# A change to a kernel

A Trainium2 kernel in Tile for eight cores. Each change is traced through the code before it is run; then its result is given, and at the end why.

## The inputs

From the reference program:

~~~python
D_MODEL = 1024
BATCH = 1
SEQ = 256
DEPTH = 2
ATTN_HEADS = 8
ATTN_HEAD_DIM = 64
ATTN_WIDTH = ATTN_HEADS * ATTN_HEAD_DIM
POOL_WINDOWS = (2, 4, 8, 16)
POOL_GROUPS = len(POOL_WINDOWS)
POOL_GROUP_DIM = 64
POOL_WIDTH = POOL_GROUPS * POOL_GROUP_DIM
SSM_GROUPS = 16
SSM_GROUP_DIM = 16
SSM_STATE = 64
SSM_WIDTH = SSM_GROUPS * SSM_GROUP_DIM
MIX_WIDTH = ATTN_WIDTH + POOL_WIDTH + SSM_WIDTH
Q_BLOCK = 128
Q_OFF = 0
K_OFF = Q_OFF + ATTN_WIDTH
V_OFF = K_OFF + ATTN_WIDTH
F_OFF = V_OFF + ATTN_WIDTH
P_OFF = F_OFF + ATTN_HEADS
S_OFF = P_OFF + POOL_WIDTH
N_IN = S_OFF + SSM_WIDTH
FFN_DIM = 2816
N_EXPERTS = 8
TOP_K = 2
EXPERT_DIM = 3584
N_DENSE = (DEPTH + 1) // 2
N_MOE = DEPTH // 2
RMS_EPS = 1e-6
DT_MIN = 1e-3
DT_MAX = 1e-1
NEG_INF = -1e30
kernel_name = "hybrid_fox_pool_s5_moe_trunk"
~~~

The reference program's inputs, by name, type and shape, before any split over the cores:

~~~text
x: bfloat16 [1, 256, 1024]
norm_mix_pre: bfloat16 [2, 1024]
norm_mix_post: bfloat16 [2, 1024]
norm_ffn_pre: bfloat16 [2, 1024]
norm_ffn_post: bfloat16 [2, 1024]
w_in: bfloat16 [2, 1024, 2056]
b_forget: bfloat16 [2, 8]
pool_w: bfloat16 [2, 4, 64, 64]
pool_scale: bfloat16 [2, 256]
ssm_a_re: bfloat16 [2, 16, 64]
ssm_a_im: bfloat16 [2, 16, 64]
ssm_b_re: bfloat16 [2, 16, 64, 16]
ssm_b_im: bfloat16 [2, 16, 64, 16]
ssm_c_re: bfloat16 [2, 16, 16, 64]
ssm_c_im: bfloat16 [2, 16, 16, 64]
ssm_d: bfloat16 [2, 16, 16]
ssm_log_dt: bfloat16 [2, 16]
ssm_w_glu: bfloat16 [2, 256, 256]
ssm_b_glu: bfloat16 [2, 256]
branch_norm_attn: bfloat16 [2, 512]
branch_norm_pool: bfloat16 [2, 256]
branch_norm_ssm: bfloat16 [2, 256]
w_out: bfloat16 [2, 1024, 1024]
ffn_w_gate: bfloat16 [1, 1024, 2816]
ffn_w_up: bfloat16 [1, 1024, 2816]
ffn_w_down: bfloat16 [1, 2816, 1024]
moe_router: bfloat16 [1, 1024, 8]
moe_w_gate: bfloat16 [1, 8, 1024, 3584]
moe_w_up: bfloat16 [1, 8, 1024, 3584]
moe_w_down: bfloat16 [1, 8, 3584, 1024]
~~~

## The kernel

This version passes the check below. Parts that the changes do not touch are left out, as marked.

~~~python
from contextlib import ExitStack
import ml_dtypes
import numpy as np
import concourse.bass as bass
from concourse import mybir
from concourse.kernels.custom_comms.mesh import tile_mesh_alltoall_device
BF = mybir.dt.bfloat16
F16 = mybir.dt.float16
F32 = mybir.dt.float32
ACT = mybir.ActivationFunctionType
ALU = mybir.AluOpType
AX = mybir.AxisListType
GROUPS = [list(range(8))]
EIGHT = ("core_a", "core_b", "hbm")
PAIRS = ("core_a", "core_b")
EPS = 1e-6
MAGIC = 12582912.0
ET = mybir.EngineType
LNEXP = "natural_log_exp_and_others"
SYNC = mybir.DependencyInfo(mybir.DependencyClass.Sync, mybir.DependencyReason.DATA)
def input_shard_spec():
    return {
# ... lines 23 to 40 left out
def _const_bf16():
    p = np.arange(128)
    ident = np.eye(128)
    tri = (p[:, None] <= p[None, :]).astype(np.float64)
    mask = np.where(p[None, :] <= p[:, None], 0.0, -1e30)
    branch = np.where(p < 64, 0, np.where(p < 96, 1, 2))
    width = np.where(p < 64, 512.0, 256.0)
    bones = (branch[:, None] == branch[None, :]) / width[None, :]
    ones = np.ones((128, 128))
    return np.concatenate([ident, tri, ones, mask, bones, ones / 1024.0], axis=1).astype(ml_dtypes.bfloat16)
def _pool_tables():
    t = np.arange(256)
    out = []
    for w in (2, 4, 8, 16):
        cnt = np.minimum(t + 1.0, w)
        a = ((t[None, :] <= t[:, None]) & (t[None, :] > t[:, None] - w)) / cnt[:, None] - np.eye(256)
        at = a.T
        out.append(np.concatenate([at[:128, :], at[128:, 128:]], axis=1))
    return np.concatenate(out, axis=0).astype(np.float16)
def _core_tables():
    out = np.zeros((8, 128, 16), np.float32)
    for r in range(8):
        e = r // 2 * 2
        out[r, :, 0:e] = 1.0
        out[r, :, 8:8 + e + 1] = 1.0
    return out.reshape(8 * 128, 16)
def kernel(tc, ins, outs):
# ... lines 68 to 81 left out
    ):
        def psA():
            return pp.tile([128, 512], F32, tag="pa", bufs=4, name="pa")
        def psD():
            return pp.tile([128, 512], F32, tag="pd", bufs=4, name="pd")
        def four_banks(tag):
            return [pp.tile([128, 512], F32, tag=tag, bufs=4, name="bank") for _ in range(4)]
        def clear(t, eng):
            if eng is nc.vector:
                eng.memset(t[:], 0.0)
            else:
                eng.activation(out=t[:], in_=iota.unsqueeze(1).to_broadcast([128, 2, 256]), func=ACT.Copy, scale=0.0)
        class Carve:
            def __init__(self):
                self.t, self.off = ap.tile([128, 2944], F32, tag="S", name="scr"), 0
            def __call__(self, n, dtype):
                w = n if dtype == F32 else (n + 1) // 2
                w = (w + 7) // 8 * 8
                a = self.t[:, self.off:self.off + w]
                self.off += w
                assert self.off <= 2944, self.off
                return a if dtype == F32 else a.bitcast(dtype)
        in_flight, resume, wgu, wd, big = [], [], [], [], {}
        def bulk(dst, src):
            d = nc.sync.dma_start(out=dst, in_=src)
            if len(in_flight) >= 4:
                tc.add_manual_dep(d.ins, in_flight[-4].ins.name, SYNC, reason="few bulk loads in flight")
            if resume:
                tc.add_manual_dep(d.ins, resume.pop().ins.name, SYNC, reason="behind an exchange")
            in_flight.append(d)
        def win_pieces(w, l):
            src = ins["w_in"][l].rearrange("(k p) n -> p k n", p=128)
            yield w[:, :, 264:296], src[:, :, bass.ds(pid * 32 + 1800, 32)]
            yield w[:, :, 256:257], src[:, :, bass.ds(pid + 1536, 1)]
            for dst, off in ((128, pid * 64 + 1024), (192, (pid // 2) * 64 + 1544), (0, pid * 64), (64, pid * 64 + 512)):
                yield w[:, :, dst:dst + 64], src[:, :, bass.ds(off, 64)]
        def new_win():
            return wp.tile([128, 8, 512], BF, tag="win", name="win")
        def wout_pieces(l):
            w = big["wout"] = wp.tile([128, 8, 1024], BF, tag="wout", name="wout")
            src = ins["w_out"][l]
            for lo, hi, p0, p1 in ((0, 512, 0, 64), (512, 768, 64, 96), (768, 1024, 96, 128)):
                rows = src[lo:hi, :].rearrange("(r p) n -> p r n", p=p1 - p0)
                n = 128 // (p1 - p0)
                for h in range(0, 8, n):
                    yield w[p0:p1, h:h + n, :], rows[:, h:h + n, :]
        def ffn_pieces():
            ffn = wp.tile([128, 8704], BF, tag="ffnw", name="ffn")
# ... lines 130 to 140 left out
        def gu_pieces(c):
            pair = [wp.tile([128, 8, 512], BF, tag=f"{key}{c}", name=f"w{c}") for key in ("moe_w_gate", "moe_w_up")]
            wgu.append(pair)
            for w, key in zip(pair, ("moe_w_gate", "moe_w_up")):
                for e in range(2):
                    lo, hi = max(512 * c, 1792 * e), min(512 * (c + 1), 1792 * (e + 1))
                    if lo >= hi:
                        continue
                    src = ins[key][0, e].rearrange("(k p) n -> p k n", p=128)[:, :, lo - 1792 * e:hi - 1792 * e]
                    step = 2 if hi - lo == 512 else 4
                    for k in range(0, 8, step):
                        yield w[:, k:k + step, lo - 512 * c:hi - 512 * c], src[:, k:k + step, :]
        def wd_pieces(n, tag):
            src = ins["moe_w_down"][0].rearrange("e (k p) n -> p (e k) n", p=128)
            w = wp.tile([128, n, 1024], BF, tag=tag, name="wd")
            k0 = len(wd)
            wd.extend(w[:, k] for k in range(n))
            for k in range(n):
                yield w[:, k, :], src[:, k0 + k, :]
# ... lines 160 to 175 left out
        queue = all_pieces()
        def pump(n, after=None):
            if after is not None:
                resume.append(nc.scalar.copy(out=tick[0:after.shape[0]], in_=after))
            for _ in range(n):
                piece = next(queue, None)
                if piece is not None:
                    bulk(*piece)
        tick = cp.tile([128, 1], F32, name="tick")
        C0 = Carve()
        hall0 = ap.tile([128, 8, 256], F16, tag="h4", bufs=2, name="hall")
        first = ExitStack()
        def open_gather(hall):
            return tc.collective(replica_groups=GROUPS, shared_outs=[hall[:, 0:4, :], hall[:, 4:8, :]], sems=2)
        cc0 = first.enter_context(open_gather(hall0))
        xraw = C0(1024, BF)[0:32, :]
        nc.sync.dma_start(out=xraw, in_=ins["x"][0])
        pid = nc.partition_id()
        cb = cp.tile([128, 768], BF, name="cb")
        nc.scalar.dma_start(out=cb[:], in_=cb_d[:, :])
        prow = cp.tile([128, 128], BF, name="prow")
        nc.vector.memset(prow[:], 0.0)
        nc.scalar.dma_start(out=prow[0:16, :], in_=ins["norm_mix_pre"].rearrange("l (k p) -> (l k) p", p=128))
        sp = cp.tile([128, 2, 4], BF, name="sp")
        for g in range(2):
            nc.gpsimd.dma_start(out=sp[64 * g:64 * g + 64, :, 2:3], in_=ins["ssm_log_dt"][:, g:g + 1].partition_broadcast(64))
        nc.gpsimd.dma_start(out=sp[:, :, 3:4], in_=ins["b_forget"][:, :].partition_broadcast(128))
        win = new_win()
        for n, key in enumerate(("ssm_a_re", "ssm_a_im")):
            nc.sync.dma_start(out=sp[:, :, n:n + 1], in_=ins[key].rearrange("l g (p o) -> (g p) l o", o=1))
        win0 = list(win_pieces(win, 0))
        for dst, src in win0[:4]:
            nc.sync.dma_start(out=dst, in_=src)
        ci = cp.tile([128, 264], F32, name="ci")
        nc.scalar.dma_start(out=ci[:], in_=ci_d[:, :])
        identb, tri256, maskb = cb[:, 0:128], cb[:, 128:384], cb[:, 384:512]
        bones, ones1k = cb[:, 512:640], cb[:, 640:768]
        onesb = cb[:, 256:384]
        iota, iota1 = ci[:, 0:256], ci[:, 1:257]
        idh = cp.tile([128, 128], F16, name="idh")
        identh = idh[:]
        tab = wp.tile([128, 4096], F32, tag="tab", name="tab")
        wglu = tab[:, 0:2048].bitcast(BF).rearrange("p (l r n) -> p l r n", l=2, r=8)
        tab_at = [2048]
        def intab(n, dtype):
            w = n if dtype == F32 else n // 2
            a = tab[:, tab_at[0]:tab_at[0] + w]
            tab_at[0] += (w + 7) // 8 * 8
            assert tab_at[0] <= 4096
            return a if dtype == F32 else a.bitcast(dtype)
        braw = intab(128, BF).rearrange("p (l n h) -> p l n h", l=2, n=2)
        craw = intab(512, BF)[0:32].rearrange("p (l n h) -> p l n h", l=2, n=2)
        nc.vector.memset(braw, 0.0)
        nc.vector.memset(craw, 0.0)
        for n, sfx in enumerate(("re", "im")):
            for g in range(2):
                nc.gpsimd.dma_start(
                    out=braw[64 * g:64 * g + 64, :, n, 16 * g:16 * g + 16],
                    in_=ins["ssm_b_" + sfx][:, g].rearrange("l p h -> p l h"),
                )
        core = cp.tile([128, 16], F32, name="core")
        nc.sync.dma_start(out=core[:], in_=ce_d[bass.ds(pid * 128, 128), :])
        xT = ap.tile([128, 8, 32], F32, name="xT")
        for k in range(8):
            if k % 4 == 0:
                pt = pp.tile([128, 4, 32], BF, tag="pa", bufs=4, name="ptx")
# ... lines 242 to 244 left out
        epst = cp.tile([128, 1], F32, name="epst")
        nc.vector.memset(epst[:], EPS)
        par = cp.tile([128, 128], F32, name="par")
        def load_par(lo, hi):
            ptp = pp.tile([128, 128], BF, tag="pa", bufs=4, name="ptp")
            nc.tensor.transpose(ptp[:, 0:hi - lo], prow[lo:hi, :], identb[lo:hi, lo:hi])
            nc.vector.tensor_copy(out=par[:, lo:hi], in_=ptp[:, 0:hi - lo])
        def gvec(n, l):
            return par[:, n * 16 + l * 8:n * 16 + l * 8 + 8]
        nc.scalar.preload_act_table_set(LNEXP)
        load_par(0, 16)
        def stay_warm(n):
            t = psD()
            for _ in range(n):
                nc.tensor.matmul(t[:], identb, cb[:, 0:512], start=True, stop=True)
        def over_t(v):
            return v.unsqueeze(2).to_broadcast([v.shape[0], 8, 32])
        def over_k(v):
            return v.unsqueeze(1).to_broadcast([v.shape[0], 8, 32])
        def rstd_of(src3, lhsT, on_vector=False):
            sq = ap.tile([128, 8, 32], BF, tag="sq", bufs=2, name="sq")
            if on_vector:
                nc.vector.tensor_tensor(out=sq[:], in0=src3, in1=src3, op=ALU.mult)
            else:
                nc.scalar.activation(out=sq[:], in_=src3, func=ACT.Square)
            ss = psA()
            for k in range(8):
                nc.tensor.matmul(ss[:, 0:32], lhsT, sq[:, k, :], start=(k == 0), stop=(k == 7))
            r = ap.tile([128, 32], F32, tag="rstd", bufs=2, name="rstd")
            nc.scalar.activation(out=r[:], in_=ss[:, 0:32], func=ACT.Ln, bias=epst[:, 0:1])
            nc.scalar.activation(out=r[:], in_=r[:], func=ACT.Exp, scale=-0.5)
            return r
        def scaled(src3, g, r, dtype, name):
            t = ap.tile([128, 8, 32], F32, tag="xg", bufs=1, name="xg")
            nc.vector.tensor_tensor(out=t[:], in0=src3, in1=over_t(g), op=ALU.mult)
            o = ap.tile([128, 8, 32], dtype, tag=name, bufs=1, name=name)
            nc.vector.tensor_tensor(out=o[:], in0=t[:], in1=over_k(r[:]), op=ALU.mult)
            return o
        def prenorm_gather(n, l, n_pump):
            hall = ap.tile([128, 8, 256], F16, tag="h4", bufs=2, name="hall")
            with open_gather(hall) as cc:
                send_gather(cc, hall, n, l, n_pump)
            return hall[:]
        def send_gather(cc, hall, n, l, n_pump=0):
            r = rstd_of(xT[:], ones1k)
            stay_warm(10)
            t = ap.tile([128, 8, 32], F32, tag="xg", bufs=1, name="xg")
            nc.vector.tensor_tensor(out=t[:], in0=xT[:], in1=over_t(gvec(n, l)), op=ALU.mult)
            h = ap.tile([128, 8, 32], F16, tag="hown", bufs=1, name="hown")
            inc = []
            for i, ks in enumerate((slice(0, 4), slice(4, 8))):
                nc.vector.tensor_tensor(
                    out=h[:, ks, :], in0=t[:, ks, :], in1=r[:].unsqueeze(1).to_broadcast([128, 4, 32]), op=ALU.mult
                )
                inc.append(
                    cc.remote_dma_broadcast_einops(
                        hall[:, ks, :].rearrange("p k (r t) -> p k r t", r=8), h[:, ks, :], remote_sem=cc.sems[i], repeat="R p k t -> S p k R t"
                    )
                )
            if n_pump:
                pump(n_pump, h[:, 4, 0:1])
            for i, ks in enumerate((slice(0, 4), slice(4, 8))):
                cc.wait_inc(cc.sems[i], inc[i], acquire=[hall[:, ks, :]])
        def postnorm_add(f3, n, l, dst=None):
            r = rstd_of(f3, ones1k)
            stay_warm(4)
            t = scaled(f3, gvec(n, l), r, F32, "mf")
            nc.vector.tensor_tensor(out=xT[:] if dst is None else dst, in0=xT[:], in1=t[:], op=ALU.add)
        send_gather(cc0, hall0, 0, 0, -1)
        first.close()
        hT = hall0[:]
        for dst, src in win0[4:]:
# ... lines 317 to 324 left out
        sd = cp.tile([128, 4], BF, name="sd")
# ... lines 326 to 330 left out
        pw = cp.tile([64, 2, 32], BF, name="pw")
# ... lines 332 to 336 left out
        pump(16)
        TT = nc.vector.tensor_tensor
        spf = cp.tile([128, 2, 4], F32, name="spf")
        nc.vector.tensor_copy(out=spf[:], in_=sp[:])
        cs = intab(1024, F16).rearrange("p (l n t) -> p l n t", l=2, n=2)
        sv = cp.tile([128, 2, 16], F32, name="sv")
        def col(i, n=1):
            return sv[:, :, i:i + n]
        def ts(out, in0, a, b, op0, op1, eng=nc.vector):
            eng.tensor_scalar(out=out, in0=in0, scalar1=a, scalar2=b, op0=op0, op1=op1)
        are, aim = spf[:, :, 0:1], spf[:, :, 1:2]
        nc.scalar.activation(out=col(0), in_=spf[:, :, 2:3], func=ACT.Exp)
        TT(out=col(1), in0=are, in1=col(0), op=ALU.mult)
        TT(out=col(2), in0=aim, in1=col(0), op=ALU.mult)
# ... lines 351 to 353 left out
        TT(out=col(2), in0=col(2), in1=col(4), op=ALU.subtract)
        ts(col(11), col(2), 0.25, 0.0, ALU.add, ALU.add)
        ts(col(12), col(11), MAGIC, MAGIC, ALU.add, ALU.subtract)
        TT(out=col(11), in0=col(11), in1=col(12), op=ALU.subtract)
        two_pi = float(2 * np.pi * (1 - 1e-6))
        ph1 = wp.tile([128, 2, 2, 256], F32, tag="moe_w_gate6", name="ph1")
        ph = [C0(512, F32).rearrange("p (n t) -> p n t", n=2), ph1[:, 0]]
        rn = [C0(512, F32).rearrange("p (n t) -> p n t", n=2), ph1[:, 1]]
        def turns(l, eng):
            for n, shift in ((0, 0.25), (1, 0.0)):
                ts(ph[l][:, n, :], iota, sv[:, l, 2:3], shift, ALU.mult, ALU.add, eng)
            ts(rn[l], ph[l], MAGIC, MAGIC, ALU.add, ALU.subtract, eng)
            eng.tensor_tensor(out=ph[l], in0=ph[l], in1=rn[l], op=ALU.subtract)
        turns(0, nc.vector)
        turns(1, nc.gpsimd)
        for n, key in ((1, "norm_mix_post"), (2, "norm_ffn_pre"), (3, "norm_ffn_post")):
            nc.gpsimd.dma_start(out=prow[n * 16:(n + 1) * 16, :], in_=ins[key].rearrange("l (k p) -> (l k) p", p=128))
        for l in range(2):
            nc.gpsimd.dma_start(out=wglu[96:128, l], in_=ins["ssm_w_glu"][l].rearrange("(r p) n -> p r n", p=32))
        for key, off, w in (("branch_norm_attn", 0, 64), ("branch_norm_pool", 64, 32), ("branch_norm_ssm", 96, 32)):
            nc.gpsimd.dma_start(out=prow[64:80, off:off + w], in_=ins[key].rearrange("l (r p) -> (l r) p", p=w))
        bglu = intab(512, BF)[96:97].rearrange("p (l n) -> p l n", l=2)
        nc.gpsimd.dma_start(out=bglu, in_=ins["ssm_b_glu"][:, :].unsqueeze(0))
        router = cp.tile([128, 8, 10], BF, name="router")
        nc.gpsimd.dma_start(out=router[:, :, 0:8], in_=ins["moe_router"][0].rearrange("(k p) e -> p k e", p=128))
        nc.gpsimd.dma_start(
            out=router[:, :, 8:10], in_=ins["moe_router"][0].rearrange("(k p) e -> p k e", p=128)[:, :, bass.ds(pid // 2 * 2, 2)]
        )
# ... lines 382 to 385 left out
        def table_rest():
            TT(out=col(5), in0=col(3), in1=col(13), op=ALU.mult)
            TT(out=col(6), in0=col(3), in1=col(14), op=ALU.mult)
            TT(out=col(7), in0=are, in1=are, op=ALU.mult)
            TT(out=col(8), in0=aim, in1=aim, op=ALU.mult)
            ts(col(5), col(5), -1.0, 0.0, ALU.add, ALU.add)
            TT(out=col(7), in0=col(7), in1=col(8), op=ALU.add)
            TT(out=col(9), in0=col(6), in1=aim, op=ALU.mult)
            TT(out=col(8), in0=col(5), in1=are, op=ALU.mult)
            nc.vector.reciprocal(out=col(7), in_=col(7))
            TT(out=col(10), in0=col(5), in1=aim, op=ALU.mult)
            TT(out=col(8), in0=col(8), in1=col(9), op=ALU.add)
            TT(out=col(9), in0=col(6), in1=are, op=ALU.mult)
            TT(out=col(8), in0=col(8), in1=col(7), op=ALU.mult)
            TT(out=col(9), in0=col(9), in1=col(10), op=ALU.subtract)
            TT(out=col(9), in0=col(9), in1=col(7), op=ALU.mult)
        ptcs = {}
        def turn_c(l):
            ptcs[l] = pp.tile([128, 2, 32], BF, tag="pd", bufs=4, name="ptc")
            for n in range(2):
                nc.tensor.transpose(ptcs[l][:, n, :], craw[:, l, n, :], identb[0:32, 0:32])
        def scaled_c(l):
            ptc = ptcs[l]
            cr, cim = sv[:, l, 8:9], sv[:, l, 9:10]
            tmp = ctmp[:, l]
            for n in range(2):
                ts(tmp[:, n, :], ptc[:, 1 - n, :], cim, 0.0, ALU.mult, ALU.add)
            nc.vector.scalar_tensor_tensor(out=cT[:, l, 0, :], in0=ptc[:, 0, :], scalar=cr, in1=tmp[:, 0, :], op0=ALU.mult, op1=ALU.subtract)
            nc.vector.scalar_tensor_tensor(out=cT[:, l, 1, :], in0=ptc[:, 1, :], scalar=cr, in1=tmp[:, 1, :], op0=ALU.mult, op1=ALU.add)
            ts(cT[:, l, 2, :], cT[:, l, 1, :], -1.0, 0.0, ALU.mult, ALU.add)
            ts(cT[:, l, 1, :], cT[:, l, 0, :], -1.0, 0.0, ALU.mult, ALU.add)
        ctmp = intab(128, F32).rearrange("p (l n h) -> p l n h", l=2, n=2)
        bT = intab(512, BF)[0:32].rearrange("p (l n h) -> p l n h", l=2, n=2)
        cT = intab(192, F16).rearrange("p (l n h) -> p l n h", l=2, n=3)
        dd = cp.tile([32, 2, 32], BF, name="dd")
        sdf = cp.tile([128, 4], F32, name="sdf")
        for l in range(2):
            ptb = pp.tile([32, 2, 128], BF, tag="pa", bufs=4, name="ptb")
            for n in range(2):
                nc.tensor.transpose(ptb[:, n, :], braw[:, l, n, :], identb)
            nc.vector.tensor_copy(out=bT[:, l], in_=ptb)
        nc.gpsimd.tensor_copy(out=idh[:], in_=identb)
        def params_rest():
            nc.gpsimd.tensor_copy(out=sdf[0:32, 0:2], in_=sd[0:32, 0:2])
            nc.gpsimd.tensor_copy(out=sdf[64:96, 2:4], in_=sd[64:96, 2:4])
            for l in range(2):
                ts(dd[:, l, :], identb[0:32, 0:32], sdf[0:32, l:l + 1], 0.0, ALU.mult, ALU.add, nc.gpsimd)
        def mixer(l, hT, win, n_pump):
            def tok(k, b):
                return hT[:, k, 128 * b:128 * (b + 1)]
            C = Carve()
            mine = ap.tile([128, 256], F16, tag="mine", name="mine")
            uT = C(256, F16)[0:32]
            p_u, p_tok, p_qk = psA(), psA(), psA()
            for ks in (range(4), range(4, 8)):
                for k in ks:
                    nc.tensor.matmul(p_u[0:32, 0:256], win[:, k, 264:296], hT[:, k, :], start=(k == 0), stop=(k == 7))
                if ks[0]:
                    nc.vector.tensor_copy(out=uT, in_=p_u[0:32, 0:256])
                    if l == 0:
                        table_rest()
# ... lines 447 to 451 left out
                if ks[0]:
# ... lines 453 to 456 left out
                    if l == 0:
                        turn_c(0)
# ... lines 459 to 462 left out
            z = ap.tile([128, 2], F32, tag="z", name="z")
            za = ap.tile([128, 2], F32, tag="za", name="za")
# ... lines 465 to 467 left out
            nc.scalar.activation(out=za3, in_=fz, func=ACT.Abs, bias=bf)
            ts(zz3, fz, bf, -1.0, ALU.add, ALU.mult)
            nc.scalar.activation(out=za[:], in_=za[:], func=ACT.Exp, scale=-1.0)
            nc.scalar.activation(out=za[:], in_=za[:], func=ACT.Ln, bias=1.0)
            vp = C(256, F16).rearrange("p (b n) -> p b n", b=2)
            nc.scalar.activation(out=vp, in_=tokv[:, :, 0:128], func=ACT.Copy)
            buh = C(512, F16).rearrange("p (n t) -> p n t", n=2)
            nc.scalar.activation(out=buh, in_=bu, func=ACT.Copy)
            zs = ap.tile([128, 2, 2], F32, tag="zs", name="zs")
            zh = ap.tile([128, 2], F16, tag="zh", name="zh")
            nc.vector.scalar_tensor_tensor(out=z[:], in0=z[:], scalar=0.0, in1=za[:], op0=ALU.max, op1=ALU.add)
# ... lines 479 to 482 left out
            for b in range(2):
                for s in range(2):
                    ts(nlb[:, b, s, :], onesb, zs[:, s, b:b + 1], 0.0, ALU.mult, ALU.add)
            qT = C(256, F16)[0:64]
            kT = C(256, F16)[0:64]
            nc.scalar.activation(out=qT, in_=p_qk[0:64, 0:256], func=ACT.Copy, scale=0.125)
            nc.vector.tensor_copy(out=kT, in_=p_qk[64:128, 0:256])
# ... lines 490 to 503 left out
            if l == 0:
                scaled_c(0)
            t1 = C(512, F16).rearrange("p (n t) -> p n t", n=2)
            t2 = C(512, F16).rearrange("p (n t) -> p n t", n=2)
            zz = C(512, F16).rearrange("p (n t) -> p n t", n=2)
            def two(n):
                return cs[:, l, n, :].unsqueeze(1).to_broadcast([128, 2, 256])
            pr = C(384, F16)
            st = ap.tile([128, 6], F32, tag="st", name="st")
            dg = C(256, F16).rearrange("p (b n) -> p b n", b=2)
            spans = ((0, 128), (128, 256))
            def rowmax(b):
                lo, n = spans[b]
                nc.vector.tensor_reduce(out=st[:, b:b + 1], in_=p_s[b][:, 0:n], axis=AX.X, op=ALU.max, negate=True)
            def soft(b):
                lo, n = spans[b]
                nc.scalar.activation(
                    out=pr[:, lo:lo + n], in_=p_s[b][:, 0:n], func=ACT.Exp, bias=st[:, b:b + 1], accum_out=st[:, 2 + b:3 + b]
                )
            def diag(b):
                nc.vector.reciprocal(out=st[:, 4 + b:5 + b], in_=st[:, 2 + b:3 + b])
                ts(dg[:, b, :], identb, st[:, 4 + b:5 + b], 0.0, ALU.mult, ALU.add)
            TT(out=t1, in0=buh, in1=two(0), op=ALU.mult)
            TT(out=t2, in0=buh, in1=two(1), op=ALU.mult)
            rowmax(0)
            rowmax(1)
            soft(0)
            soft(1)
            nc.scalar.preload_act_table_set("gelu_apprx_tanh_and_others")
            TT(out=t1[:, 0, :], in0=t1[:, 0, :], in1=t2[:, 1, :], op=ALU.add)
            TT(out=t1[:, 1, :], in0=t1[:, 1, :], in1=t2[:, 0, :], op=ALU.subtract)
            diag(0)
            diag(1)
            for n in range(2):
# ... lines 538 to 566 left out
            if l == 0:
                turn_c(1)
                scaled_c(1)
# ... lines 570 to 573 left out
            mix = ap.tile([128, 8, 32], F16, tag="mix", name="mix")
# ... lines 575 to 588 left out
            mf = ap.tile([128, 8, 32], F32, tag="mf", name="mf")
# ... lines 590 to 595 left out
            r = rstd_of(mf[:], bones, True)
            mn = scaled(mf[:], par[:, 64 + 8 * l:72 + 8 * l], r, F16, "mn")
# ... lines 598 to 603 left out
        def new_part():
            part = ap.tile([128, 2, 8, 4, 32], F16, tag="h4", bufs=2, name="part")
            return [part[:, h] for h in range(2)]
        class Halves:
            def __init__(self, rec):
                self.rec = rec.rearrange("p (h r f) -> p h r f", h=2, r=8)
                self.stack, self.inc = ExitStack(), []
                self.cc = self.stack.enter_context(tc.collective(replica_groups=GROUPS, shared_outs=[self.half(0), self.half(1)], sems=2))
            def half(self, h):
                return self.rec[:, h].rearrange("p r f -> p (r f)")
            def send(self, part):
                h = len(self.inc)
                self.inc.append(
                    self.cc.remote_dma_broadcast_einops(
                        self.half(h), part.rearrange("p s m t -> p (s m t)"), remote_sem=self.cc.sems[h], rearrange="R p (S f) -> S p (R f)"
                    )
                )
            def close(self):
                for h in range(2):
                    self.cc.wait_inc(self.cc.sems[h], self.inc[h], acquire=[self.half(h)])
                self.stack.close()
                return [self.rec[:, h] for h in range(2)]
        def sum_halves(recs):
            p_f = psA()
            for h, rec in enumerate(recs):
                for r in range(8):
                    nc.tensor.matmul(p_f[:, 128 * h:128 * (h + 1)], identb, rec[:, r, :], start=(r == 0), stop=(r == 7))
            return p_f[:, 0:256].rearrange("p (m t) -> p m t", m=8)
# ... lines 632 to 637 left out
        S = Carve()
        hid = S(768, F16).rearrange("p (m t) -> p m t", m=3)
        halves = Halves(S(2048, F16))
        for m, w in enumerate((128, 128, 96)):
# ... lines 642 to 646 left out
            sg = ap.tile([128, 256], F32, tag="sg", bufs=2, name="sg")
# ... lines 648 to 672 left out
        htok = ap.tile([128, 2, 1024], BF, tag="h4", bufs=2, name="htok")
        p_l = psD()
        lg = ap.tile([128, 2, 10], F32, tag="lg", name="lg")
        for h in range(2):
# ... lines 677 to 683 left out
            for b in range(2):
                p_h = pp.tile([128, 4, 128], F16, tag="pd", bufs=4, name="p_h")
# ... lines 686 to 690 left out
        top = ap.tile([128, 2, 8], F32, tag="top", name="top")
        tmp = ap.tile([128, 2, 2, 8], F32, tag="tmp", name="tmp")
        ge = ap.tile([128, 2, 2, 8], F32, tag="ge", name="ge")
        rank = ap.tile([128, 4], F32, tag="rank", name="rank")
        gate = ap.tile([128, 2, 3], F32, tag="gate", name="gate")
        gateh = ap.tile([128, 2, 2], F16, tag="gateh", name="gateh")
# ... lines 697 to 699 left out
        TT(out=tmp[:], in0=l8, in1=le8, op=ALU.is_equal)
        TT(out=ge[:], in0=l8, in1=le8, op=ALU.is_gt)
        TT(out=tmp[:], in0=tmp[:], in1=lower, op=ALU.mult)
        nc.vector.max(out=top[:, 0, :], in_=lg[:, 0, 0:8])
        TT(out=tmp[:], in0=tmp[:], in1=ge[:], op=ALU.add)
        nc.vector.max(out=top[:, 1, :], in_=lg[:, 1, 0:8])
        nc.vector.tensor_reduce(out=rank[:], in_=tmp[:].rearrange("p b e j -> p (b e) j"), axis=AX.X, op=ALU.add)
        selh = ap.tile([128, 4], F16, tag="selh", name="selh")
# ... lines 708 to 714 left out
        off = ap.tile([128, 4], F32, tag="off", name="off")
        ts(off[:], selh[:], -1000.0, 1000.0, ALU.mult, ALU.add)
        pos = ap.tile([128, 4], F32, tag="pos", name="pos")
        cnt = ap.tile([128, 4], mybir.dt.int32, tag="cnt", name="cnt")
        TT(out=pos[:], in0=p_p[:, 0:4], in1=off[:], op=ALU.add)
        ts(cnt[:, 0:2], p_p[:, 4:6], 1.0, 0.0, ALU.max, ALU.add)
        sel = ap.tile([128, 2, 2, 256], BF, tag="sel", name="sel")
        def select(e, b):
            ts(sel[:, e, b, :], iota1, pos[:, 2 * b + e:2 * b + e + 1], 0.0, ALU.is_equal, ALU.add)
        select(0, 0)
        select(0, 1)
        high = ap.tile([128, 2], F32, tag="high", name="high")
# ... lines 727 to 729 left out
        def load_count(e):
            n_sel = nc.values_load(
                cnt[0:1, e:e + 1],
                engines=[ET.PE],
                min_val=1,
                max_val=256,
                skip_runtime_bounds_check_because="a count of at most 256 tokens, raised to at least 1 on the vector engine",
            )
            nc.tensor.move_shape([regs[e]], [[(1, n_sel)]])
        load_count(0)
        def mm_n(e, o, lhsT, rhs, start, stop):
            nc.tensor.matmul(o.shape_from_register(regs[e]), lhsT, rhs.shape_from_register(regs[e]), start=start, stop=stop)
        S = Carve()
# ... lines 743 to 761 left out
        def gate_up(m):
            e = m // 14
            cw, mo = wgu[m // 4], 128 * (m % 4)
            p_a = gu[m % 4]
            for g in range(2):
                for k in range(8):
                    mm_n(e, p_a[:, 256 * g:256 * (g + 1)], cw[g][:, k, mo:mo + 128], hs[e][:, k, :], k == 0, k == 7)
            sg = ap.tile([128, 256], F32, tag="sg", bufs=2, name="sg")
            nc.scalar.activation(out=sg[:], in_=p_a[:, 0:256], func=ACT.Silu)
            TT(out=hid[m], in0=sg[:], in1=p_a[:, 256:512], op=ALU.mult)
        selT = ap.tile([128, 2, 2, 256], BF, tag="selT", name="selT")
        gcol = ap.tile([128, 4], F32, tag="gcol", name="gcol")
        hid1 = wp.tile([128, 16, 256], BF, tag="moe_w_gate0", name="hid1")
        hid2 = wp.tile([128, 8, 256], BF, tag="moe_w_up0", name="hid2")
# ... lines 776 to 810 left out
        yT = wp.tile([128, 2, 2, 1024], F16, tag="moe_w_gate1", name="yT")
        part = new_part()
        rec = wp.tile([128, 2048], F16, tag="moe_w_up1", name="rec")
        halves = Halves(rec[:])
        def turn(e, m0):
            pt = pp.tile([128, 2, 256], F16, tag="pa", bufs=4, name="pt")
            for j in range(2):
                for m in range(2):
                    nc.tensor.transpose(pt[:, j, 128 * m:128 * (m + 1)], y[e][:, m0 + m, 128 * j:128 * (j + 1)], identh)
            for j in range(2):
                ts(yT[:, e, j, 128 * m0:128 * m0 + 256], pt[:, j, :], gcol[:, 2 * e + j:2 * e + j + 1], 0.0, ALU.mult, ALU.add)
# ... lines 822 to 850 left out
        xo = ap.tile([128, 8, 32], BF, tag="xo", name="xo")
        postnorm_add(sum_halves(halves.close()), 3, 1, xo[:])
        ob = Carve()(1024, BF)[0:32, :].rearrange("p (h f) -> p h f", h=2)
        oall = [wp.tile([32, 8, 512], BF, tag=t, name="oall") for t in ("wout", "win")]
        with tc.collective(replica_groups=GROUPS, shared_outs=[t[:] for t in oall], sems=2) as cc:
            inc = []
            for h in range(2):
                p_o = pp.tile([128, 512], BF, tag="pa", bufs=4, name="p_o")
# ... lines 859 to 862 left out
            for h in range(2):
                cc.wait_inc(cc.sems[h], inc[h], acquire=[oall[h][:]])
                nc.sync.dma_start(out=out[0].rearrange("(r p) f -> p r f", p=32)[:, :, 512 * h:512 * (h + 1)], in_=oall[h][:])
~~~

## The check

Each version is built for the chip and then run in the instruction-level simulator with its race detector on. The run must end, and the outputs must be finite and agree with the reference within bounds. A version can fail by a data race, a semaphore race, a deadlock, NaN or inf, wrong values, a read of memory that it has not written, or a refusal by the build. The simulator fills memory that was never written with NaN and refuses most reads of bytes that still belong to an earlier tile. Tile gives a tile its slot at its first write; tiles of one tag take their slots in the order in which the code first writes them, while other ready work may be reordered; a deadlock over slots is found when the kernel is built. The race detector takes semaphore waits and drains, with what follows from them, as order. Queue order serves between TensorE's matmuls and transposes, except in the row-tile case below; on another engine it does not order a compute instruction's write after an earlier compute instruction's read, whatever the distance. It also counts as data races, when nothing orders them, two engines on one PSUM bank and 32-partition quadrant, reads included; two matmuls from different row tiles of one tiling mode into one bank and quadrant; and two Pool instructions in which different Q7 cores both read or both write the same 16 partitions, the cores being counted from each operand's start partition. A wait on an engine's compute instruction covers its earlier compute instructions. Most reads of SBUF or PSUM bytes last written under another tensor's name are refused, padding included.

## Change 1, to the kernel above

~~~diff
--- before.py
+++ after.py
@@ -198,14 +198,11 @@
         nc.scalar.dma_start(out=prow[0:16, :], in_=ins["norm_mix_pre"].rearrange("l (k p) -> (l k) p", p=128))
         sp = cp.tile([128, 2, 4], BF, name="sp")
         for g in range(2):
-            nc.gpsimd.dma_start(out=sp[64 * g:64 * g + 64, :, 2:3], in_=ins["ssm_log_dt"][:, g:g + 1].partition_broadcast(64))
-        nc.gpsimd.dma_start(out=sp[:, :, 3:4], in_=ins["b_forget"][:, :].partition_broadcast(128))
+            nc.scalar.dma_start(out=sp[64 * g:64 * g + 64, :, 2:3], in_=ins["ssm_log_dt"][:, g:g + 1].partition_broadcast(64))
+        nc.scalar.dma_start(out=sp[:, :, 3:4], in_=ins["b_forget"][:, :].partition_broadcast(128))
         win = new_win()
         for n, key in enumerate(("ssm_a_re", "ssm_a_im")):
             nc.sync.dma_start(out=sp[:, :, n:n + 1], in_=ins[key].rearrange("l g (p o) -> (g p) l o", o=1))
-        win0 = list(win_pieces(win, 0))
-        for dst, src in win0[:4]:
-            nc.sync.dma_start(out=dst, in_=src)
         ci = cp.tile([128, 264], F32, name="ci")
         nc.scalar.dma_start(out=ci[:], in_=ci_d[:, :])
         identb, tri256, maskb = cb[:, 0:128], cb[:, 128:384], cb[:, 384:512]
@@ -229,10 +226,13 @@
         nc.vector.memset(craw, 0.0)
         for n, sfx in enumerate(("re", "im")):
             for g in range(2):
-                nc.gpsimd.dma_start(
+                nc.sync.dma_start(
                     out=braw[64 * g:64 * g + 64, :, n, 16 * g:16 * g + 16],
                     in_=ins["ssm_b_" + sfx][:, g].rearrange("l p h -> p l h"),
                 )
+        win0 = list(win_pieces(win, 0))
+        for dst, src in win0[:4]:
+            nc.sync.dma_start(out=dst, in_=src)
         core = cp.tile([128, 16], F32, name="core")
         nc.sync.dma_start(out=core[:], in_=ce_d[bass.ds(pid * 128, 128), :])
         xT = ap.tile([128, 8, 32], F32, name="xT")
@@ -261,7 +261,7 @@
             return v.unsqueeze(2).to_broadcast([v.shape[0], 8, 32])
         def over_k(v):
             return v.unsqueeze(1).to_broadcast([v.shape[0], 8, 32])
-        def rstd_of(src3, lhsT, on_vector=False):
+        def sums_of(src3, lhsT, on_vector=False):
             sq = ap.tile([128, 8, 32], BF, tag="sq", bufs=2, name="sq")
             if on_vector:
                 nc.vector.tensor_tensor(out=sq[:], in0=src3, in1=src3, op=ALU.mult)
@@ -270,13 +270,21 @@
             ss = psA()
             for k in range(8):
                 nc.tensor.matmul(ss[:, 0:32], lhsT, sq[:, k, :], start=(k == 0), stop=(k == 7))
+            return ss
+        def weighted(src3, g):
+            t = ap.tile([128, 8, 32], F32, tag="xg", bufs=1, name="xg")
+            nc.vector.tensor_tensor(out=t[:], in0=src3, in1=over_t(g), op=ALU.mult)
+            return t
+        def rstd_of(ss):
             r = ap.tile([128, 32], F32, tag="rstd", bufs=2, name="rstd")
             nc.scalar.activation(out=r[:], in_=ss[:, 0:32], func=ACT.Ln, bias=epst[:, 0:1])
             nc.scalar.activation(out=r[:], in_=r[:], func=ACT.Exp, scale=-0.5)
             return r
-        def scaled(src3, g, r, dtype, name):
-            t = ap.tile([128, 8, 32], F32, tag="xg", bufs=1, name="xg")
-            nc.vector.tensor_tensor(out=t[:], in0=src3, in1=over_t(g), op=ALU.mult)
+        def normed(src3, g, lhsT, dtype, name, on_vector=False, warm=0):
+            ss = sums_of(src3, lhsT, on_vector)
+            t = weighted(src3, g)
+            stay_warm(warm)
+            r = rstd_of(ss)
             o = ap.tile([128, 8, 32], dtype, tag=name, bufs=1, name=name)
             nc.vector.tensor_tensor(out=o[:], in0=t[:], in1=over_k(r[:]), op=ALU.mult)
             return o
@@ -285,11 +293,11 @@
             with open_gather(hall) as cc:
                 send_gather(cc, hall, n, l, n_pump)
             return hall[:]
-        def send_gather(cc, hall, n, l, n_pump=0):
-            r = rstd_of(xT[:], ones1k)
-            stay_warm(10)
-            t = ap.tile([128, 8, 32], F32, tag="xg", bufs=1, name="xg")
-            nc.vector.tensor_tensor(out=t[:], in0=xT[:], in1=over_t(gvec(n, l)), op=ALU.mult)
+        def send_gather(cc, hall, n, l, n_pump=0, warm=10):
+            ss = sums_of(xT[:], ones1k)
+            t = weighted(xT[:], gvec(n, l))
+            stay_warm(warm)
+            r = rstd_of(ss)
             h = ap.tile([128, 8, 32], F16, tag="hown", bufs=1, name="hown")
             inc = []
             for i, ks in enumerate((slice(0, 4), slice(4, 8))):
@@ -306,11 +314,9 @@
             for i, ks in enumerate((slice(0, 4), slice(4, 8))):
                 cc.wait_inc(cc.sems[i], inc[i], acquire=[hall[:, ks, :]])
         def postnorm_add(f3, n, l, dst=None):
-            r = rstd_of(f3, ones1k)
-            stay_warm(4)
-            t = scaled(f3, gvec(n, l), r, F32, "mf")
+            t = normed(f3, gvec(n, l), ones1k, F32, "mf", warm=4)
             nc.vector.tensor_tensor(out=xT[:] if dst is None else dst, in0=xT[:], in1=t[:], op=ALU.add)
-        send_gather(cc0, hall0, 0, 0, -1)
+        send_gather(cc0, hall0, 0, 0, -1, 4)
         first.close()
         hT = hall0[:]
         for dst, src in win0[4:]:
@@ -334,8 +340,24 @@
                 out=pw[:, l, :],
                 in_=ins["pool_w"][l].rearrange("g c d -> (g c) d")[bass.ds((pid // 2) * 64, 64), bass.ds((pid % 2) * 32, 32)],
             )
-        pump(16)
+        for n, key in ((1, "norm_mix_post"), (2, "norm_ffn_pre"), (3, "norm_ffn_post")):
+            nc.sync.dma_start(out=prow[n * 16:(n + 1) * 16, :], in_=ins[key].rearrange("l (k p) -> (l k) p", p=128))
+        pump(2)
+        for l in range(2):
+            nc.sync.dma_start(out=wglu[96:128, l], in_=ins["ssm_w_glu"][l].rearrange("(r p) n -> p r n", p=32))
+        for key, off, w in (("branch_norm_attn", 0, 64), ("branch_norm_pool", 64, 32), ("branch_norm_ssm", 96, 32)):
+            nc.sync.dma_start(out=prow[64:80, off:off + w], in_=ins[key].rearrange("l (r p) -> (l r) p", p=w))
+        pump(2)
+        bglu = intab(512, BF)[96:97].rearrange("p (l n) -> p l n", l=2)
+        nc.sync.dma_start(out=bglu, in_=ins["ssm_b_glu"][:, :].unsqueeze(0))
+        router = cp.tile([128, 8, 10], BF, name="router")
+        nc.sync.dma_start(out=router[:, :, 0:8], in_=ins["moe_router"][0].rearrange("(k p) e -> p k e", p=128))
+        nc.sync.dma_start(
+            out=router[:, :, 8:10], in_=ins["moe_router"][0].rearrange("(k p) e -> p k e", p=128)[:, :, bass.ds(pid // 2 * 2, 2)]
+        )
+        pump(12)
         TT = nc.vector.tensor_tensor
+        PT = nc.gpsimd.tensor_tensor
         spf = cp.tile([128, 2, 4], F32, name="spf")
         nc.vector.tensor_copy(out=spf[:], in_=sp[:])
         cs = intab(1024, F16).rearrange("p (l n t) -> p l n t", l=2, n=2)
@@ -352,9 +374,6 @@
         ts(col(2), col(2), float(1.0 / (2 * np.pi)), 0.0, ALU.mult, ALU.add)
         ts(col(4), col(2), MAGIC, MAGIC, ALU.add, ALU.subtract)
         TT(out=col(2), in0=col(2), in1=col(4), op=ALU.subtract)
-        ts(col(11), col(2), 0.25, 0.0, ALU.add, ALU.add)
-        ts(col(12), col(11), MAGIC, MAGIC, ALU.add, ALU.subtract)
-        TT(out=col(11), in0=col(11), in1=col(12), op=ALU.subtract)
         two_pi = float(2 * np.pi * (1 - 1e-6))
         ph1 = wp.tile([128, 2, 2, 256], F32, tag="moe_w_gate6", name="ph1")
         ph = [C0(512, F32).rearrange("p (n t) -> p n t", n=2), ph1[:, 0]]
@@ -364,66 +383,52 @@
                 ts(ph[l][:, n, :], iota, sv[:, l, 2:3], shift, ALU.mult, ALU.add, eng)
             ts(rn[l], ph[l], MAGIC, MAGIC, ALU.add, ALU.subtract, eng)
             eng.tensor_tensor(out=ph[l], in0=ph[l], in1=rn[l], op=ALU.subtract)
+        ts(col(11), col(2), 0.25, 0.0, ALU.add, ALU.add, nc.gpsimd)
+        ts(col(12), col(11), MAGIC, MAGIC, ALU.add, ALU.subtract, nc.gpsimd)
+        PT(out=col(11), in0=col(11), in1=col(12), op=ALU.subtract)
         turns(0, nc.vector)
         turns(1, nc.gpsimd)
-        for n, key in ((1, "norm_mix_post"), (2, "norm_ffn_pre"), (3, "norm_ffn_post")):
-            nc.gpsimd.dma_start(out=prow[n * 16:(n + 1) * 16, :], in_=ins[key].rearrange("l (k p) -> (l k) p", p=128))
-        for l in range(2):
-            nc.gpsimd.dma_start(out=wglu[96:128, l], in_=ins["ssm_w_glu"][l].rearrange("(r p) n -> p r n", p=32))
-        for key, off, w in (("branch_norm_attn", 0, 64), ("branch_norm_pool", 64, 32), ("branch_norm_ssm", 96, 32)):
-            nc.gpsimd.dma_start(out=prow[64:80, off:off + w], in_=ins[key].rearrange("l (r p) -> (l r) p", p=w))
-        bglu = intab(512, BF)[96:97].rearrange("p (l n) -> p l n", l=2)
-        nc.gpsimd.dma_start(out=bglu, in_=ins["ssm_b_glu"][:, :].unsqueeze(0))
-        router = cp.tile([128, 8, 10], BF, name="router")
-        nc.gpsimd.dma_start(out=router[:, :, 0:8], in_=ins["moe_router"][0].rearrange("(k p) e -> p k e", p=128))
-        nc.gpsimd.dma_start(
-            out=router[:, :, 8:10], in_=ins["moe_router"][0].rearrange("(k p) e -> p k e", p=128)[:, :, bass.ds(pid // 2 * 2, 2)]
-        )
         nc.scalar.activation(out=col(13), in_=col(11), func=ACT.Sin, scale=two_pi)
         nc.scalar.activation(out=col(14), in_=col(2), func=ACT.Sin, scale=two_pi)
         nc.scalar.activation(out=cs[:, 0], in_=ph[0], func=ACT.Sin, scale=two_pi)
         nc.scalar.preload_act_table_set(LNEXP)
-        def table_rest():
-            TT(out=col(5), in0=col(3), in1=col(13), op=ALU.mult)
-            TT(out=col(6), in0=col(3), in1=col(14), op=ALU.mult)
-            TT(out=col(7), in0=are, in1=are, op=ALU.mult)
-            TT(out=col(8), in0=aim, in1=aim, op=ALU.mult)
-            ts(col(5), col(5), -1.0, 0.0, ALU.add, ALU.add)
-            TT(out=col(7), in0=col(7), in1=col(8), op=ALU.add)
-            TT(out=col(9), in0=col(6), in1=aim, op=ALU.mult)
-            TT(out=col(8), in0=col(5), in1=are, op=ALU.mult)
-            nc.vector.reciprocal(out=col(7), in_=col(7))
-            TT(out=col(10), in0=col(5), in1=aim, op=ALU.mult)
-            TT(out=col(8), in0=col(8), in1=col(9), op=ALU.add)
-            TT(out=col(9), in0=col(6), in1=are, op=ALU.mult)
-            TT(out=col(8), in0=col(8), in1=col(7), op=ALU.mult)
-            TT(out=col(9), in0=col(9), in1=col(10), op=ALU.subtract)
-            TT(out=col(9), in0=col(9), in1=col(7), op=ALU.mult)
-        ptcs = {}
-        def turn_c(l):
-            ptcs[l] = pp.tile([128, 2, 32], BF, tag="pd", bufs=4, name="ptc")
+        PT(out=col(5), in0=col(3), in1=col(13), op=ALU.mult)
+        PT(out=col(6), in0=col(3), in1=col(14), op=ALU.mult)
+        PT(out=col(7), in0=are, in1=are, op=ALU.mult)
+        PT(out=col(8), in0=aim, in1=aim, op=ALU.mult)
+        ts(col(5), col(5), -1.0, 0.0, ALU.add, ALU.add, nc.gpsimd)
+        PT(out=col(7), in0=col(7), in1=col(8), op=ALU.add)
+        PT(out=col(9), in0=col(6), in1=aim, op=ALU.mult)
+        PT(out=col(8), in0=col(5), in1=are, op=ALU.mult)
+        nc.vector.reciprocal(out=col(7), in_=col(7))
+        PT(out=col(10), in0=col(5), in1=aim, op=ALU.mult)
+        PT(out=col(8), in0=col(8), in1=col(9), op=ALU.add)
+        PT(out=col(9), in0=col(6), in1=are, op=ALU.mult)
+        PT(out=col(8), in0=col(8), in1=col(7), op=ALU.mult)
+        PT(out=col(9), in0=col(9), in1=col(10), op=ALU.subtract)
+        PT(out=col(9), in0=col(9), in1=col(7), op=ALU.mult)
+        ctmp = intab(128, F32).rearrange("p (l n h) -> p l n h", l=2, n=2)
+        cc2 = C0(128, F32).rearrange("p (l n h) -> p l n h", l=2, n=2)
+        def scaled_c():
+            cr = sv[:, :, 8:9].to_broadcast([128, 2, 32])
+            cim = sv[:, :, 9:10].to_broadcast([128, 2, 32])
             for n in range(2):
-                nc.tensor.transpose(ptcs[l][:, n, :], craw[:, l, n, :], identb[0:32, 0:32])
-        def scaled_c(l):
-            ptc = ptcs[l]
-            cr, cim = sv[:, l, 8:9], sv[:, l, 9:10]
-            tmp = ctmp[:, l]
+                PT(out=ctmp[:, :, n, :], in0=cc2[:, :, 1 - n, :], in1=cim, op=ALU.mult)
             for n in range(2):
-                ts(tmp[:, n, :], ptc[:, 1 - n, :], cim, 0.0, ALU.mult, ALU.add)
-            nc.vector.scalar_tensor_tensor(out=cT[:, l, 0, :], in0=ptc[:, 0, :], scalar=cr, in1=tmp[:, 0, :], op0=ALU.mult, op1=ALU.subtract)
-            nc.vector.scalar_tensor_tensor(out=cT[:, l, 1, :], in0=ptc[:, 1, :], scalar=cr, in1=tmp[:, 1, :], op0=ALU.mult, op1=ALU.add)
-            ts(cT[:, l, 2, :], cT[:, l, 1, :], -1.0, 0.0, ALU.mult, ALU.add)
-            ts(cT[:, l, 1, :], cT[:, l, 0, :], -1.0, 0.0, ALU.mult, ALU.add)
-        ctmp = intab(128, F32).rearrange("p (l n h) -> p l n h", l=2, n=2)
+                PT(out=cc2[:, :, n, :], in0=cc2[:, :, n, :], in1=cr, op=ALU.mult)
+            PT(out=cT[:, :, 0, :], in0=cc2[:, :, 0, :], in1=ctmp[:, :, 0, :], op=ALU.subtract)
+            PT(out=cc2[:, :, 1, :], in0=cc2[:, :, 1, :], in1=ctmp[:, :, 1, :], op=ALU.add)
+            ts(cT[:, :, 2, :], cc2[:, :, 1, :], -1.0, 0.0, ALU.mult, ALU.add, nc.gpsimd)
+            ts(cT[:, :, 1, :], cT[:, :, 0, :], -1.0, 0.0, ALU.mult, ALU.add, nc.gpsimd)
         bT = intab(512, BF)[0:32].rearrange("p (l n h) -> p l n h", l=2, n=2)
         cT = intab(192, F16).rearrange("p (l n h) -> p l n h", l=2, n=3)
         dd = cp.tile([32, 2, 32], BF, name="dd")
         sdf = cp.tile([128, 4], F32, name="sdf")
+        ptb = pp.tile([32, 4, 128], BF, tag="pa", bufs=4, name="ptb")
         for l in range(2):
-            ptb = pp.tile([32, 2, 128], BF, tag="pa", bufs=4, name="ptb")
             for n in range(2):
-                nc.tensor.transpose(ptb[:, n, :], braw[:, l, n, :], identb)
-            nc.vector.tensor_copy(out=bT[:, l], in_=ptb)
+                nc.tensor.transpose(ptb[:, 2 * l + n, :], braw[:, l, n, :], identb)
+        nc.vector.tensor_copy(out=bT, in_=ptb[:].rearrange("p (l n) h -> p l n h", l=2))
         nc.gpsimd.tensor_copy(out=idh[:], in_=identb)
         def params_rest():
             nc.gpsimd.tensor_copy(out=sdf[0:32, 0:2], in_=sd[0:32, 0:2])
@@ -441,9 +446,7 @@
                 for k in ks:
                     nc.tensor.matmul(p_u[0:32, 0:256], win[:, k, 264:296], hT[:, k, :], start=(k == 0), stop=(k == 7))
                 if ks[0]:
-                    nc.vector.tensor_copy(out=uT, in_=p_u[0:32, 0:256])
-                    if l == 0:
-                        table_rest()
+                    nc.scalar.copy(out=uT, in_=p_u[0:32, 0:256])
                 for b in range(2):
                     for k in ks:
                         nc.tensor.matmul(
@@ -455,7 +458,9 @@
                     for n in range(2):
                         nc.tensor.matmul(bu[:, n, :], bT[:, l, n, :], uT, start=True, stop=True)
                     if l == 0:
-                        turn_c(0)
+                        ptc = pp.tile([128, 4, 32], BF, tag="pd", bufs=4, name="ptc")
+                        for i in range(4):
+                            nc.tensor.transpose(ptc[:, i, :], craw[:, i // 2, i % 2, :], identb[0:32, 0:32])
                 for k in ks:
                     nc.tensor.matmul(p_qk[:, 0:256], win[:, k, 0:128], hT[:, k, :], start=(k == 0), stop=(k == 7))
             tokv = p_tok[:].rearrange("p (b n) -> p b n", b=2)
@@ -465,16 +470,28 @@
             zz3 = z[:].unsqueeze(2)
             za3 = za[:].unsqueeze(2)
             bf = spf[:, l, 3:4]
+            buh = C(512, F16).rearrange("p (n t) -> p n t", n=2)
+            vp = C(256, F16).rearrange("p (b n) -> p b n", b=2)
+            qT = C(256, F16)[0:64]
+            kT = C(256, F16)[0:64]
+            t1 = C(512, F16).rearrange("p (n t) -> p n t", n=2)
+            t2 = C(512, F16).rearrange("p (n t) -> p n t", n=2)
+            zz = C(512, F16).rearrange("p (n t) -> p n t", n=2)
+            def two(n):
+                return cs[:, l, n, :].unsqueeze(1).to_broadcast([128, 2, 256])
             nc.scalar.activation(out=za3, in_=fz, func=ACT.Abs, bias=bf)
             ts(zz3, fz, bf, -1.0, ALU.add, ALU.mult)
             nc.scalar.activation(out=za[:], in_=za[:], func=ACT.Exp, scale=-1.0)
+            nc.scalar.activation(out=buh, in_=bu, func=ACT.Copy)
             nc.scalar.activation(out=za[:], in_=za[:], func=ACT.Ln, bias=1.0)
-            vp = C(256, F16).rearrange("p (b n) -> p b n", b=2)
+            nc.scalar.activation(out=qT, in_=p_qk[0:64, 0:256], func=ACT.Copy, scale=0.125)
+            nc.scalar.copy(out=kT, in_=p_qk[64:128, 0:256])
             nc.scalar.activation(out=vp, in_=tokv[:, :, 0:128], func=ACT.Copy)
-            buh = C(512, F16).rearrange("p (n t) -> p n t", n=2)
-            nc.scalar.activation(out=buh, in_=bu, func=ACT.Copy)
+            if l == 0:
+                nc.scalar.copy(out=cc2, in_=ptc[:].rearrange("p (l n) h -> p l n h", l=2))
             zs = ap.tile([128, 2, 2], F32, tag="zs", name="zs")
             zh = ap.tile([128, 2], F16, tag="zh", name="zh")
+            TT(out=t1, in0=buh, in1=two(0), op=ALU.mult)
             nc.vector.scalar_tensor_tensor(out=z[:], in0=z[:], scalar=0.0, in1=za[:], op0=ALU.max, op1=ALU.add)
             nc.vector.tensor_copy(out=zh[:], in_=z[:])
             nc.vector.tensor_copy(out=zs[:, 0, :], in_=zh[:])
@@ -482,11 +499,10 @@
             nlb = C(512, F16).rearrange("p (b s n) -> p b s n", b=2, s=2)
             for b in range(2):
                 for s in range(2):
-                    ts(nlb[:, b, s, :], onesb, zs[:, s, b:b + 1], 0.0, ALU.mult, ALU.add)
-            qT = C(256, F16)[0:64]
-            kT = C(256, F16)[0:64]
-            nc.scalar.activation(out=qT, in_=p_qk[0:64, 0:256], func=ACT.Copy, scale=0.125)
-            nc.vector.tensor_copy(out=kT, in_=p_qk[64:128, 0:256])
+                    ts(nlb[:, b, s, :], onesb, zs[:, s, b:b + 1], 0.0, ALU.mult, ALU.add, nc.gpsimd if s else nc.vector)
+            if l == 0:
+                scaled_c()
+            TT(out=t2, in0=buh, in1=two(1), op=ALU.mult)
             p_d = psA()
             nc.tensor.matmul(p_d[0:64, 0:256], vp[:, 0, 64:128], apool[:, 0:256], start=True, stop=False)
             nc.tensor.matmul(p_d[0:64, 128:256], vp[:, 1, 64:128], apool[:, 256:384], start=False, stop=True)
@@ -501,13 +517,6 @@
             nc.tensor.matmul(p_s[1][:, 128:256], identb, maskb, start=False, stop=False)
             nc.tensor.matmul(p_s[0][:, 0:128], qT[:, 0:128], kT[:, 0:128], start=False, stop=True)
             nc.tensor.matmul(p_s[1][:, 0:256], qT[:, 128:256], kT, start=False, stop=True)
-            if l == 0:
-                scaled_c(0)
-            t1 = C(512, F16).rearrange("p (n t) -> p n t", n=2)
-            t2 = C(512, F16).rearrange("p (n t) -> p n t", n=2)
-            zz = C(512, F16).rearrange("p (n t) -> p n t", n=2)
-            def two(n):
-                return cs[:, l, n, :].unsqueeze(1).to_broadcast([128, 2, 256])
             pr = C(384, F16)
             st = ap.tile([128, 6], F32, tag="st", name="st")
             dg = C(256, F16).rearrange("p (b n) -> p b n", b=2)
@@ -522,18 +531,17 @@
                 )
             def diag(b):
                 nc.vector.reciprocal(out=st[:, 4 + b:5 + b], in_=st[:, 2 + b:3 + b])
-                ts(dg[:, b, :], identb, st[:, 4 + b:5 + b], 0.0, ALU.mult, ALU.add)
-            TT(out=t1, in0=buh, in1=two(0), op=ALU.mult)
-            TT(out=t2, in0=buh, in1=two(1), op=ALU.mult)
+                ts(dg[:, b, :], identb, st[:, 4 + b:5 + b], 0.0, ALU.mult, ALU.add, nc.gpsimd)
+            TT(out=t1[:, 0, :], in0=t1[:, 0, :], in1=t2[:, 1, :], op=ALU.add)
             rowmax(0)
             rowmax(1)
+            TT(out=t1[:, 1, :], in0=t1[:, 1, :], in1=t2[:, 0, :], op=ALU.subtract)
             soft(0)
             soft(1)
             nc.scalar.preload_act_table_set("gelu_apprx_tanh_and_others")
-            TT(out=t1[:, 0, :], in0=t1[:, 0, :], in1=t2[:, 1, :], op=ALU.add)
-            TT(out=t1[:, 1, :], in0=t1[:, 1, :], in1=t2[:, 0, :], op=ALU.subtract)
             diag(0)
             diag(1)
+            stay_warm(4)
             for n in range(2):
                 nc.vector.tensor_tensor_scan(
                     out=zz[:, n, :], data0=sv[:, l, 3:4].to_broadcast([128, 256]), data1=t1[:, n, :], initial=0.0, op0=ALU.mult, op1=ALU.add
@@ -565,8 +573,6 @@
             nc.scalar.activation(out=mine[96:128, :], in_=ys, func=ACT.Gelu_apprx_tanh)
             pump(n_pump, mine[96:128, 0:1])
             if l == 0:
-                turn_c(1)
-                scaled_c(1)
                 load_par(0, 32)
                 load_par(32, 64)
                 load_par(64, 96)
@@ -593,8 +599,7 @@
             nc.scalar.activation(out=gz, in_=pg[96:128], func=ACT.Tanh, scale=0.5)
             nc.scalar.preload_act_table_set(LNEXP)
             nc.vector.scalar_tensor_tensor(out=mf[96:128], in0=gz, scalar=1.0, in1=mf[96:128], op0=ALU.add, op1=ALU.mult)
-            r = rstd_of(mf[:], bones, True)
-            mn = scaled(mf[:], par[:, 64 + 8 * l:72 + 8 * l], r, F16, "mn")
+            mn = normed(mf[:], par[:, 64 + 8 * l:72 + 8 * l], bones, F16, "mn", True)
             p_x = psA()
             po = p_x[:, 0:256].rearrange("p (m t) -> p m t", m=8)
             for m in range(8):
~~~

### Trace

1. The hunks in order.
 - `sp` loads move from the gpsimd queue to scalar. `win0` moves below the `braw` loads, which go to sync.
 - `rstd_of`/`scaled` become `sums_of`, `weighted`, `rstd_of`, `normed` (tags `sq`, `rstd`, `xg`, `pa`). `normed` calls `stay_warm(warm)` with default 0. `send_gather` and `postnorm_add` follow.
 - `prow`, `wglu`, `bglu` and `router` loads move to sync between `pump(2)`, `pump(2)`, `pump(12)`.
 - Columns 5 to 14 of `sv` move largely to Pool.
 - `cc2 = C0(128, F32)` is new. `scaled_c` runs on Pool for both layers. `ptb` becomes one [32, 4, 128] tile.
 - In `mixer`, `uT` is copied by ScalarE, one `ptc` [128, 4, 32] holds four transposes, and ScalarE copies it to `cc2`. Carve order changes. Half of `nlb` and all of `dg` go to Pool. A `stay_warm(4)` is added.
 - The branch norm uses `normed(..., bones, F16, "mn", True)`.

2. Queue moves. Does any moved load cast or transpose? The Trainium skill (DMA: Bandwidth & Descriptors) ties casts and accumulates to gpsimd, and these loads do neither: `sp`, `braw`, `prow`, `wglu`, `bglu` and `router` are BF tiles loaded as before. `nc.vector.memset(braw, 0.0)` still precedes the `braw` loads and is tracked on the same tile. `pid` is set before `win_pieces(win, 0)`. `win0[:4]` is issued before `win0[4:]`. All 16 pieces are still pumped.

3. `tab` carving. `bglu` now precedes `cs`. Words of the printed carves: 2048, `braw` 64 gives 2112, `craw` 256 gives 2368, `bglu` 256 gives 2624, `cs` 512 gives 3136, `ctmp` 128 gives 3264, `bT` 256 gives 3520, `cT` 96 gives 3616. The assert allows 4096.

4. Norm helpers. `ss` stays in its `pa` bank while `weighted` fills `xg` and `stay_warm` fills a `pd` bank; then `rstd_of(ss)` reads it. `xg` has one slot, and its reader (`o` or `h`) is traced before the next `weighted` call. The multiply order `src * g * r` is unchanged. With `warm=0`, `psD()` is called and nothing writes the tile; a slot is given only at a first write, so none is held.

5. Pool arithmetic on `sv`. `PT` operands are all SBUF: `sv`, `spf`. `col(11)` and `col(12)` are written on Pool before the `Sin` that reads `col(11)`; `col(13)` and `col(14)` are written before `col(5)` and `col(6)`. The formulas match the removed `table_rest` line by line. The only VectorE step, `nc.vector.reciprocal(out=col(7), ...)`, is a tracked cross-engine dependence.

6. `scaled_c` values. `ctmp[n] = cc2[1-n]*cim` is computed before `cc2` is scaled by `cr`. Then slot 0 is `cr*re - cim*im`, the updated `cc2[1]` is `cr*im + cim*re`, slot 2 is its negative, and slot 1 is the negative of slot 0. This equals the removed code. Shapes: `sv[:, :, 8:9]` is [128, 2, 1], broadcast to [128, 2, 32]; `cc2[:, :, n, :]` is [128, 2, 32]. The PSUM source is brought out by `nc.scalar.copy(out=cc2, in_=ptc...)`, so Pool never touches PSUM.

7. Pool partitions. New Pool instructions (`nlb`, `dg`, `scaled_c`, `sv`) start at partition 0 over 128 partitions, so each core meets only its own 16 there. No two differ in start partition among them.

8. Bank sizes. `ptb` is 4*128*2 = 1024 bytes and `ptc` is 256 bytes; both fit a 2 KiB bank. The transposes do not accumulate, and their 32- or 128-element runs are even. `kT` is read at partitions 64 to 127 and written at 0 to 63 by ScalarE, which may read PSUM.

9. Carve space. `C0` holds `xraw` 512, `ph[0]` 512, `rn[0]` 512 and `cc2` 128 = 1664 words, below 2944. In `mixer` the same pieces are carved in another order, so the sum is unchanged and each is carved before use.

10. Lifetime of `C0`. `cc2` lives in the `C0` tile, tag `S`. Inside `mixer(0)`, `C = Carve()` names a second `S` tile. Its first write is `nc.scalar.copy(out=uT, in_=p_u[0:32, 0:256])`. The `cc2` copy and all of `scaled_c()` come later in the code. Before the change, the last printed accesses of `C0` were `ph[0]` and `rn[0]`, ahead of the mixer. Does `S` have two slots?

11. Slots of `S`. The pool defaults are left out, so bytes decide.
 - `wp`, one slot each: `win` 8192, `wout` 16384, `ffnw` 17408, `tab` 16384, and 14 gate/up chunks of 8192 = 114688. Sum 173056.
 - `cp` printed: `cb` 1536, `ci` 1056, `par` 512, `prow` 256, `idh` 256, the rest near 690; about 4300.
 - `ap` printed: `S` 11776, `h4` 8192, `xT` 1024, `sq` 1024, `rstd` 256, `xg` 1024, `hown` 512, `mf` 1024, `mn` 512, `mine` 512, `mix` 512, `sg` 2048, `sel` 2048, `selT` 2048, `xo` 512, small ones about 400; about 33400.
 - The total is near 210800. The Trainium skill (SBUF) gives about 208 KiB usable. About 2200 bytes remain, so another 11776 does not fit, and `S` has one slot.

12. Consequence. The `uT` copy must wait until the last access of `C0`, that is `ts(cT...)`'s input read and the `PT` work on `cc2`. Is that alone a cycle? `cc2` needs `ptc`; `ptc` needs `craw` and `identb`; `scaled_c` needs `sv`, `ctmp` and `cT`. None of these reads the new `S` tile. If ready work may be moved ahead here, this edge alone would only delay `uT`.

13. The `pd` order can close it. `ptc` has tag `pd`. The statement just ahead of it is `nc.tensor.matmul(bu[:, n, :], bT[:, l, n, :], uT, ...)`. If `bu` sits in `pd`, its first write precedes that of `ptc`, because tiles of one tag are first written in code order. Then: `ptc` waits for `bu`, `bu` for `uT`, `uT` for the release of `C0`, the release for `scaled_c`, `scaled_c` for `cc2`, and `cc2` for `ptc`. That is a closed cycle on every schedule.

14. Which tag has `bu`? The line that makes it is left out. The printed `p_u, p_tok, p_qk = psA(), psA(), psA()` names the mixer's `pa` banks without `bu`, though all are needed together, and `bu` is made in the second half. A `pd` bank is the likelier reading, but it is not shown. With a `pa` bank, and if ready work may be moved ahead, step 12 leaves a legal order.

15. Remaining mixer edits. `t1` reads `buh` and `cs`, both written earlier. `dg` on Pool reads `st` after the reciprocal. The new `stay_warm(4)` takes a `pd` slot whose only accessors are its own matmuls, so it is released. The left-out readers of `cT`, `bT` and `kT` see the same names.

16. Weighing. The arithmetic, operand rules, carving and queue moves hold. The riskiest access is the write of `cc2` in the old single-slot `S` tile after the new one is first written. It becomes a slot cycle if `bu` shares tag `pd` with `ptc`, which is likely but rests on an unprinted line. The forecast is a deadlock found at build; otherwise a pass.

Verdict before the run: it deadlocks (chance of passing: 30 in 100).

### Result

The version deadlocked.

~~~text
concourse.bass_interp.DeadlockException: Deadlock detected!
Tile scr_299 (needed by I-324, InstTensorCopy from kernel.py::449) is waiting for a slot of tag 'S' of pool 'act' (bufs=1); all of that tag's slots are held by scr_109.
If the tiles on a line above must be live at the same time, raise bufs= for their tag or give some of them another tag.
Core 0, ins I-334, InstMatmult from kernel.py::459 deadlocked waiting for instruction I-324, InstTensorCopy from kernel.py::449 to complete in instruction I-334
Core 0, ins I-335, InstMatmult from kernel.py::459 deadlocked waiting for instruction I-324, InstTensorCopy from kernel.py::449 to complete in instruction I-335
Core 0, ins I-335, InstMatmult from kernel.py::459 deadlocked waiting for instruction I-334, InstMatmult from kernel.py::459 to start in instruction I-335
Core 0, ins I-337, InstMatmult from kernel.py::463 deadlocked waiting for instruction I-335, InstMatmult from kernel.py::459 to start in instruction I-337
Core 0, ins I-337, InstMatmult from kernel.py::463 deadlocked waiting for instruction I-334, InstMatmult from kernel.py::459 to start in instruction I-337
Core 0, ins I-338, InstMatmult from kernel.py::463 deadlocked waiting for instruction I-337, InstMatmult from kernel.py::463 to start in instruction I-338
Core 0, ins I-339, InstMatmult from kernel.py::463 deadlocked waiting for instruction I-338, InstMatmult from kernel.py::463 to start in instruction I-339
Core 0, ins I-339, InstMatmult from kernel.py::463 deadlocked waiting for instruction I-337, InstMatmult from concourse/kernel
~~~

## Trying a fix

Steps 10 to 13 found this cycle. scr_109 is C0, held by cc2; scr_299 is the mixer's carve, first written by I-324, the uT copy. I-334 and I-335 are the bu matmuls, I-337 to I-339 transposes into ptc. The message is cut there. cc2 needs storage outside S.

~~~diff
--- before.py
+++ after.py
@@ -409,5 +409,5 @@
         PT(out=col(9), in0=col(9), in1=col(7), op=ALU.mult)
         ctmp = intab(128, F32).rearrange("p (l n h) -> p l n h", l=2, n=2)
-        cc2 = C0(128, F32).rearrange("p (l n h) -> p l n h", l=2, n=2)
+        cc2 = intab(128, F32).rearrange("p (l n h) -> p l n h", l=2, n=2)
         def scaled_c():
             cr = sv[:, :, 8:9].to_broadcast([128, 2, 32])
~~~

With cc2 in tab, the last printed accesses of C0 are those of ph[0] and rn[0], which need nothing from the mixer, so S is released before uT. The printed carves of tab grow from 3616 to 3744 words of 4096, with no new allocation. A left-out intab call of more than 352 words would trip the assert. A second fault hidden in the Pool work or the added stay_warm is possible; a pass is likelier. Chance of passing: 83 in 100.

The patched version passed the check.

The run confirms the move and bears out the forecast; the patched version was not run on a chip. The patch cures the fault: `C0` no longer has to outlive the mixer's first transposes. It gives up 128 of the free words of `tab` and no part of the change. A separate tile in `cp`, 512 bytes, looks possible by the printed sums. The Pool work and the added `stay_warm(4)` ran only with the rest, so neither is proven by itself.

## Why change 1 failed

The rule comes from the message and the Tile order: a tile gets its slot at its first write, and that slot frees only after the last access of the tile that held it. In the kernel before the change, as far as it is printed, `C0` served only `xraw`, `ph[0]` and `rn[0]`, all finished without the mixer. That protected the `uT` copy. Why the transposes wait for `bu` is likely a shared tag `pd`.

On a chip. The build stops while the instructions are being ordered, so no program exists and nothing reaches a chip.

The trace in hindsight. The forecast was right. Steps 10 to 13 decided it. Step 11's single slot is confirmed by `bufs=1`.

Step 11 is false in one sum: "small ones about 400". The printed small `ap` tiles come to 588 bytes before padding, so `ap` is at least 33612, the total at least 210972 and the remainder less than 2020, not "About 2200"; 11776 still does not fit.

Steps 13 and 14 rested on the unprinted line that makes `bu`. The result settles that the transposes wait for the `bu` matmuls, while the tag stays likely. The trace named no second fault, and the patched version, which passed, shows none.

To carry over. When a change places a new value in a scratch tile whose tag has one slot, trace its last access against the first write of the next tile of that tag, and check whether any access of that value, from its write to its last read, depends, even through PSUM tag order, on that first write.
